# A change to a kernel

A Trainium2 kernel in raw Bass. Each change is traced through the code before it is run; then its result is given, and at the end why.

## The inputs

From the reference program:

~~~python
D_MODEL = 1024
BATCH = 1
SEQ = 256
DEPTH = 2
GRID_W = 64
CTX_LEN = 256
N_MIXERS = 3
HEAD_DIM = 64
ROPE_BASE = 10000.0
ROPE_PAIRS_PER_AXIS = HEAD_DIM // 4
Q_BLOCK = 128
NORM_EPS = 1e-6
NEG_INF = -1e30
DIFF_HEADS = D_MODEL // (2 * HEAD_DIM)
NA_HEADS = D_MODEL // HEAD_DIM
NA_KH_MAX = 8
NA_KW = 16
SWA_HEADS = D_MODEL // HEAD_DIM
SWA_KV_HEADS = SWA_HEADS // 4
SWA_WINDOW = 128
D_FF = 2816
CONV_W = 3
N_LAYERS_A = (DEPTH + N_MIXERS - 1) // N_MIXERS
N_LAYERS_B = (DEPTH + N_MIXERS - 2) // N_MIXERS
N_LAYERS_C = (DEPTH + N_MIXERS - 3) // N_MIXERS
N_BRANCH = 4
BRANCH_WIDTH = D_MODEL // N_BRANCH
NSA_HEADS = BRANCH_WIDTH // HEAD_DIM
NSA_CMP_LEN = 32
NSA_CMP_STRIDE = 16
NSA_CMP_HIDDEN = 2 * HEAD_DIM
NSA_SEL_LEN = 64
NSA_N_SEL = 16
NSA_WINDOW = 512
NSA_FORCE_BONUS = 1.0e4
POOL_WINDOWS = (2, 4, 8, 16)
POOL_GROUP = BRANCH_WIDTH // len(POOL_WINDOWS)
CONV_WIDTH = 3
FOX_HEADS = BRANCH_WIDTH // HEAD_DIM
ROPE_THETA = 500000.0
ROPE_DIM = HEAD_DIM // 4
def setup_inputs(seed=0):
    out = dict(first_inputs(seed))
    for name, value in second_inputs(seed + 1).items():
        if name != "x":
            out[name + "_2"] = value
    return out
def setup_inputs(seed=0):
    import zlib
    import numpy as np
    out = dict(_drawn_inputs(seed))
    spreads = {}
    factors = {'cmp_pos_2': 4.752, 'cmp_b1_2': 23.454, 'cmp_b2_2': 8.0}
    for name, (base, spread) in spreads.items():
        noise = np.random.default_rng([zlib.crc32(name.encode()), seed]).standard_normal(out[name].shape)
        drawn = base * np.exp(spread * noise) if base else spread * noise
        out[name] = __import__('jax').numpy.asarray(drawn.astype(out[name].dtype))
    for name, factor in factors.items():
        out[name] = (out[name] * factor).astype(out[name].dtype)
    return out
~~~

## The kernel

This version passes the check below. Parts that the changes do not touch are left out, as marked.

~~~python
from contextlib import ExitStack
import concourse.bass as bass
import numpy as np
from concourse import mybir
F32 = mybir.dt.float32
F32R = mybir.dt.float32r
U32 = mybir.dt.uint32
ALU = mybir.AluOpType
ACT = mybir.ActivationFunctionType
AX = mybir.AxisListType.X
P = 128
D = 1024
DT = 8
FF = 2816
FT = 22
HALF_FT = 11
# ... lines 17 to 19 left out
UNIT = 2048
# ... lines 21 to 41 left out
def small_plan():
    at, n = {}, 0
# ... lines 44 to 48 left out
        at[name] = n
        n += w
    return at, n
SM, NSM = small_plan()
SMALL_CUT = SM["fconv"]
def const_plan():
    at, n = {}, 0
# ... lines 56 to 59 left out
        at[name] = n
        n += w
    return at, n
CO, NCO = const_plan()
CONST_CUT = 130
LATE = {"c2": 0, "s2": 256, "causal": 512, "icnt": 640, "cb2v": 1152, "poolw": 1280, "w2": 1792}
NLATE = 2304
def constants():
# ... lines 68 to 72 left out
    def put(name, a):
        a = np.asarray(a, np.float32)
        to, at = (late, LATE) if name in LATE else (c, CO)
        to[:, at[name]:at[name] + a.shape[1]] = a
# ... lines 77 to 106 left out
    at_row = lambda a: 1.0 * (p % 32 == a)
    rows = [[on * at_row(1), on * (at_row(0) - at_row(1)), on * (at_row(2) + at_row(3))]
            for on in (1.0 * (p % 64 < 32), 1.0 * (p % 64 >= 32))]
# ... lines 110 to 119 stand in the diff
    keys, every, runs = [], [], []
    def add(key, pool_every=1, run=True):
        keys.append(key)
        every.append(pool_every)
        if run:
            runs.append(key)
    def add_ada(b, k):
# ... lines 127 to 141 stand in the diff
        add_ada(2, k)
        run_ada(2, k)
    for i in range(2, 4):
        add(("wo", 0, i), 1000, run=False)
# ... lines 146 to 152 stand in the diff
        add_ada(4, m)
    for j in range(HALF_FT):
        add(("up", 0, HALF_FT + j), 2)
    for m in range(DT):
        add(("down", 0, 1, m), 2)
    for i in (4, 5, 6, 7, 0, 1, 2, 3):
        add(("qkv", 1, i), 1000)
        if i == 5:
            for k in range(ada_units(5)):
                add_ada(5, k)
    for i in range(8, 12):
        add(("qkv", 1, i), 1)
    for i in range(4):
# ... lines 166 to 172 stand in the diff
            add(("down", 1, half, m), 1000)
    for l in range(2):
        for i in (2, 0, 1, 3, 4, 5, 6):
# ... lines 176 to 185 left out
        for n in range(2, 4):
            for j in range(4):
                add(("in", l, 15 + 4 * MERGE_ORDER[n] + j), 1)
# ... lines 189 to 198 stand in the diff
UNIT_OF = {k: n for n, k in enumerate(KEYS)}
NU = len(KEYS)
def unit_shape(key):
    kind, l = key[0], key[1]
    if kind == "ada":
        return 1, 2048
    if kind == "down":
        return HALF_FT, 128
    if kind == "cmp":
        return 16, 128
    if kind == "qkv" and key[2] >= 8:
# ... lines 210 to 217 left out
def unit_products(key):
# ... lines 219 to 225 left out
    if kind == "qkv" and key[2] >= 8:
        return 4 if key[2] % 2 else 1
    if kind == "qkv":
        return 1 if l == 1 and key[2] < 4 else 2
    if key in (("wo", 1, 3), ("out", 0, 3), ("out", 1, 3)):
        return 2
    if kind in ("wo", "up"):
        return 2 if l == 0 else 1
    return 1
SHAPE = [unit_shape(k) for k in KEYS]
# ... lines 236 to 238 left out
    GEMM_BEFORE[key_] = gemm_count
    gemm_count += unit_products(key_)
def product(key, j=0):
# ... lines 242 to 247 stand in the diff
    on_pool = [[False, v in SPLIT_AT and SPLIT_AT[v] % POOL_EVERY[v] == 0] for v in range(NU)]
    count = {False: 0, True: 0}
    value = []
    for v in range(NU):
        if v not in SPLIT_AT:
            value.append(None)
            continue
# ... lines 255 to 266 left out
NORM_AT = {n: a for a, n in enumerate(NORM_T)}
# ... lines 268 to 284 left out
def split_base(n):
    return DT * sum(SPLIT_HALVES[:SPLIT_NORMS.index(n)])
def bass_two_block_decoder(nc, wstream, first, small, consts, late, rpb, xin, out):
    ctx = ExitStack()
    with ctx:
        def sb(name, shape, dt=F32, stack=ctx):
            return stack.enter_context(nc.sbuf_tensor(name, shape, dt))
        def sem(name):
            return ctx.enter_context(nc.semaphore(name))
# ... lines 294 to 296 left out
        RAW = sb("RAW", [P, 3, UNIT])
# ... lines 298 to 301 left out
        TMP = sb("TMP", [P, 10, 512])
        CB = sb("CB", [P, DT, 32])
# ... lines 304 to 311 left out
        ONES = sb("ONES", [P, 2])
        Q, K, V, HH, HL = [None] * 2, [None] * 2, [None] * 2, [None] * 2, [None] * 2
        with ExitStack() as scope:
            Q[0] = sb("Q0", [P, DT, 512], F32, scope)
            K[0] = sb("K0", [P, DT, 512], F32, scope)
            V[0] = sb("V0", [P, 4, D], F32, scope)
            JUNK = sb("JUNK", [P, P], F32, scope)
            PP = sb("PP", [P, 7, 512], F32, scope)
# ... lines 320 to 326 stand in the diff
            V[1] = sb("V1", [P, 4, D], F32, scope)
            BI = sb("BI", [P, 2, 2, 16, 64], F32, scope)
            BR = sb("BR", [P, 2, 16, 64], F32, scope)
            PA = sb("PA", [P, 4, 512], F32, scope)
        LATEC = sb("LATEC", [P, NLATE])
        with ExitStack() as scope:
            HHL = sb("HHL", [P, 2, FT, 256], F32R, scope)
# ... lines 334 to 351 left out
        NB, AB = bank[6], bank[7]
# ... lines 353 to 360 left out
        ONE32, FILL = PP[:, 1, 0:32], PP[:, 2, :]
        IDENT = const_at("ident", 0, 128)
        ONE, MHALF = ONES[:, 0:1], ONES[:, 1:2]
# ... lines 364 to 371 left out
        d_small, d_const, d_tables, d_late, d_out = (
            sem(n) for n in ("d_small", "d_const", "d_tables", "d_late", "d_out"))
        d_x = [sem(f"d_x{a}") for a in range(2)]
        d_first = [sem(f"d_first{a}") for a in range(6)]
        strip_mm, strip_sb = (sem(n) for n in ("strip_mm", "strip_sb"))
        f_mm, f_row, f_sel, f_par, f_gain = (sem(n) for n in ("f_mm", "f_row", "f_sel", "f_par", "f_gain"))
# ... lines 378 to 384 stand in the diff
            sem(n) for n in ("x_res", "x_low", "x_sq", "x_sq_v", "sq_acc", "sq_sum", "g_pair"))
        ms_done, rs_done, rs_bc = (sem(n) for n in ("ms_done", "rs_done", "rs_bc"))
        n_scaled, n_hi, n_shift, n_lo_v, n_lo_p = (
            sem(n) for n in ("n_scaled", "n_hi", "n_shift", "n_lo_v", "n_lo_p"))
        qk_sb, rot_v, rot_c, v_sb = (sem(n) for n in ("qk_sb", "rot_v", "rot_c", "v_sb"))
        att_qk, att_mask, att_max, att_exp, att_r, att_tr, att_pt, att_pv, att_o = (
            sem("att_" + n) for n in ("qk", "mask", "max", "exp", "r", "tr", "pt", "pv", "o"))
        mix_v, mix_p, o_sq, o_ms, o_rs, o_norm, o_tr, o_hi, o_lo = (
            sem(n) for n in ("mix_v", "mix_p", "o_sq", "o_ms", "o_rs", "o_norm", "o_tr", "o_hi", "o_lo"))
        bias_sb = sem("bias_sb")
        up_aff, up_tap, up_silu, up_mul, h_hi, h_lo = (
            sem(n) for n in ("up_aff", "up_tap", "up_silu", "up_mul", "h_hi", "h_lo"))
        sb_copy, flat, flat_hi, flat_lo, cm_zero = (
            sem(n) for n in ("sb_copy", "flat", "flat_hi", "flat_lo", "cm_zero"))
        raw_hi, raw_lo, raw_copy, raw_rs, rs_kept, x_gain = (
            sem(n) for n in ("raw_hi", "raw_lo", "raw_copy", "raw_rs", "rs_kept", "x_gain"))
        last_tr, last_v, last_a = (sem(n) for n in ("last_tr", "last_v", "last_a"))
        nrot_v, nrot_c, fx_v, fx_a, fx_tr, gs_a, gs_v = (
            sem(n) for n in ("nrot_v", "nrot_c", "fx_v", "fx_a", "fx_tr", "gs_a", "gs_v"))
        cmp_mm, cmp_v, cmp_a = (sem(n) for n in ("cmp_mm", "cmp_v", "cmp_a"))
        cs_v, cs_exp, nsa_o = (sem(n) for n in ("cs_v", "cs_exp", "nsa_o"))
        g_tanh, g_v, m_tanh, pads = (sem(n) for n in ("g_tanh", "g_v", "m_tanh", "pads"))
        conv_v, pool_v, pool_mm, t_out = (sem(n) for n in ("conv_v", "pool_v", "pool_mm", "t_out"))
        z_mul, z_hi, z_lo = (sem(n) for n in ("z_mul", "z_hi", "z_lo"))
        br_v, acc_p, acc_v, acc_tr, acc_hi, acc_lo = (
# ... lines 410 to 417 stand in the diff
                for h in range(2):
                    e.wait_ge(w_lo_p if LO_ON_POOL[v - 3][h] else w_lo_v, LO_VALUE[v - 3][h])
            e.dma_start(RAW[:, v % 3, 0:size], wstream[v, :, 0:size]).then_inc(d_raw[v % 3], 16)
        def ahead(key):
            return SPLIT_AT[UNIT_OF[key]] + (3 if key[:2] == ("qkv", 0) else 2)
        def split_hi(e, u):
# ... lines 424 to 429 left out
            for h in range(2):
                a, z = cut(v, h)
                e.activation(WH[:, u % 3, a:z], RAW[:, v % 3, a:z], ACT.Copy).then_inc(w_hi, 1)
        def split_lo(e, u, pool):
# ... lines 434 to 436 left out
            for h in range(2):
                if LO_ON_POOL[v][h] == pool:
                    a, z = cut(v, h)
                    e.wait_ge(w_hi, 2 * u + h + 1)
                    e.tensor_tensor(WL[:, u % 3, a:z], RAW[:, v % 3, a:z], WH[:, u % 3, a:z].bitcast(F32),
                                    ALU.subtract).then_inc(w_lo_p if pool else w_lo_v, 1)
        def weights(key):
            v = UNIT_OF[key]
# ... lines 445 to 447 left out
        def wait_weights(e, v, k):
            nk = SHAPE[v][0]
            for h, first in enumerate((0, (nk + 1) // 2)):
                if k == first:
                    e.wait_ge(w_lo_p if LO_ON_POOL[v][h] else w_lo_v, LO_VALUE[v][h])
        def mm3(e, o, lh, ll, rh, rl, start, stop):
            e.matmul(o, lh, rh, start=start, stop=False)
            e.matmul(o, lh, rl, start=False, stop=False)
# ... lines 456 to 462 stand in the diff
            e.wait_ge(d_raw[v % 3], 16 * (v // 3 + 1))
# ... lines 464 to 489 stand in the diff
        def pe_ada_turn(e, b):
            e.wait_ge(ada_row, b)
            for q in range(4):
                mm = e.transpose(AB[:, q * P:q * P + P], TMP[:, 9, q * P:q * P + P], IDENT)
            mm.then_inc(ada_fin, 1)
        def dve_ada_halves(e, b):
            t = 32 + 8 * (b - 5)
            to = ADA[:, 1, t:t + 8, :].rearrange("p (c q) v -> p c q v", c=2)
            part = AB[:, :].rearrange("p (q k c s) -> p k c q s", q=4, k=2, c=2)
            bias = small_at("adab", 48 + t, 8).rearrange("p (c q) -> p c q", c=2).unsqueeze(3)
            e.wait_ge(ada_fin, b)
            e.tensor_tensor(to, part[:, 0, :, :, 0:2], bias.to_broadcast([P, 2, 4, 2]), ALU.add).then_inc(ada_half, 1)
            e.wait_ge(ada_half, b - 4)
            e.tensor_tensor(to, part[:, 1, :, :, 0:2], to, ALU.add).then_inc(ada_par, 1)
        def dve_ada(e, b):
            if b >= 5:
                dve_ada_halves(e, b)
                return
            l, t = b // 3, 16 * (b % 3)
            bias = small_at("adab", 48 * l + t, 16).rearrange("p (j q) -> p j q", j=4).unsqueeze(3)
            e.wait_ge(ada_fin, b)
            e.tensor_tensor(ADA[:, l, t:t + 16, :].rearrange("p (j q) v -> p j q v", j=4),
                            AB[:, :].rearrange("p (q j s) -> p j q s", q=4, j=4)[:, :, :, 0:2],
                            bias.to_broadcast([P, 4, 4, 2]), ALU.add).then_inc(ada_par, 1)
        def dve_gain(e, l, which):
            p = 1 if which == 0 else 4
            g = small_at("nmix" if which == 0 else "nffn", 8 * l, 8).unsqueeze(2).to_broadcast([P, 8, 2])
            e.wait_ge(ada_par, ada_done(l, p))
# ... lines 518 to 523 left out
        def pe_first(e, j):
            if j == 0:
                e.wait_ge(c_silu, 1)
# ... lines 527 to 534 left out
        def act_first_row(e, j):
# ... lines 536 to 538 left out
            e.activation(TMP[:, 9, 0:256], AB[:, 0:256], ACT.Copy).then_inc(f_row, 1)
# ... lines 540 to 614 left out
        def pe_strip_sums(e):
            e.wait_ge(c_zero, 1)
            for n in (512, 512, 512, 256):
                pe_constant(e, bank[0], n)
            e.wait_ge(c_zero, 4)
# ... lines 620 to 625 left out
        def dve_strips(e):
            e.wait_ge(strip_mm, 1)
            e.tensor_copy(PP[:, 0, :], NB[:, :]).then_inc(strip_sb, 1)
# ... lines 629 to 642 left out
        def dve_mean(e, n):
# ... lines 644 to 653 left out
            sums = NB[:, 0:nt] if n == 0 else NB[:, 0:64 * nt:64]
            e.tensor_scalar(MS[:, 0:nt], sums, 1.0 / D, EPS, ALU.mult, ALU.add).then_inc(ms_done, 1)
        def rs_columns(n):
            return 4 if n == 5 else NORM_T[n] // P
        def pool_rsqrt(e, n):
# ... lines 659 to 662 left out
            e.tensor_tensor(RS[:, 0:nt], MS[:, 0:nt], MHALF.to_broadcast([P, nt]), ALU.pow).then_inc(rs_done, 1)
# ... lines 664 to 678 left out
        def dve_scale(e, n, m):
# ... lines 680 to 686 left out
            if m >= 3:
                lo, at = (n_lo_p, (m - 3) // 2) if (m - 3) % 2 else (n_lo_v, (m - 3) // 2)
                e.wait_ge(lo, base // 2 + at * H + H)
# ... lines 690 to 692 left out
        def act_norm(e, n, m, free):
# ... lines 694 to 698 left out
            elif m == 0 and n < 4:
                e.wait_ge(ada_par, ada_done(n // 2, 0 if n % 2 == 0 else 3))
# ... lines 701 to 820 left out
        QKV_ORDER = (tuple(range(8)), (4, 5, 6, 7, 0, 1, 2, 3))
# ... lines 822 to 825 left out
            return 32 + (2 * u if u < 4 else 8 + u - 4)
        def qk_slot(u):
# ... lines 828 to 834 stand in the diff
                    continue
                if u >= 3:
                    e.wait_ge(qk_sb, qk_outputs_before(l, u - 2))
                if l == 1:
                    for k in QKV_ADA.get(("qkv", 1, i), ()):
                        if k > 1:
                            pe_ada(e, 5, k)
                    if u == 7:
                        pe_ada_turn(e, 5)
                if l == 1 and i < 4:
                    pe_wide(e, ("qkv", l, i), [bank[b][:, 0:256], bank[b][:, 256:512]], 256, NH, NL, nothing)
                else:
                    outs = [bank[b][:, :], bank[b + 1][:, :]]
                    if u == 0:
                        pe_high_first(e, n, ("qkv", l, i), outs, 512, False)
# ... lines 850 to 859 stand in the diff
            key, pr, kh = ("qkv", l, 8 + i), i // 2, i % 2
            v, wh, wl = weights(key)
            for t in range(4):
# ... lines 863 to 866 left out
                if i == 2 and t == 3:
                    e.wait_ge(ada_par, 5 if l else 1)
# ... lines 869 to 876 left out
        def act_qkv(e, l):
            for u, i in enumerate(QKV_ORDER[l]):
                key = ("qkv", l, i)
# ... lines 880 to 883 left out
                if l == 1 and isq:
                    e.wait_ge(gemm, product(key))
                    e.activation(dst[:, 2 * i:2 * i + 2, :], pair(bank[b]), ACT.Copy, scale=scale).then_inc(qk_sb, 1)
                else:
                    for j in range(2):
                        m = 2 * (i % 4) + j
                        o = bank[b + j]
                        e.wait_ge(gemm, product(key, j))
                        if l == 1:
# ... lines 893 to 895 left out
                            continue
                        n = 2 * u + j
                        e.activation(dst[:, m, 256:512], o[:, 256:512], ACT.Copy, scale=scale).then_inc(qk_sb, 1)
                        if n >= 4:
                            e.wait_ge(rot_v, 3 * (n - 4) + 1)
# ... lines 901 to 907 stand in the diff
            for i in range(4):
                key = ("qkv", l, 8 + i)
                for t in range(4 if i % 2 else 0):
                    if i == 3 and t < 2:
                        (act_na_exp if l else act_diff_exp)(e, t)
                    e.wait_ge(gemm, product(key, t))
                    e.activation(V[l][:, t, 256 * (i - 1):256 * (i - 1) + 512], bank[4 * (i // 2) + t],
                                 ACT.Copy).then_inc(v_sb, 1)
                if l == 1 and i == 2:
# ... lines 917 to 924 stand in the diff
                    n, m = 2 * u + j, 2 * (i % 4) + j
                    a, s = TMP[:, n % 4, 0:256], TMP[:, n % 4, 256:512]
# ... lines 927 to 930 left out
                    e.wait_ge(rot_v, 3 * n + 1)
                    e.tensor_tensor(s, s, const_at("s1", 0, 256), ALU.mult).then_inc(rot_v, 1)
# ... lines 933 to 940 stand in the diff
                split_lo(e, ahead(("qkv", l, i)), True)
                dst = Q[0] if i < 4 else K[0]
# ... lines 943 to 950 left out
            for i in range(3):
                split_lo(e, ahead(("qkv", l, 8 + i)), True)
# ... lines 953 to 967 left out
        def pe_out_turn(e, h):
            e.wait_ge(o_norm, h + 1)
            if h == 0:
                e.wait_ge(ada_par, 2)
            else:
                e.wait_ge(o_lo, h)
            for q in range(4):
                mm = e.transpose(AB[:, q * P:q * P + P], TMP[:, 7 + h % 2, q * P:q * P + P], IDENT)
# ... lines 976 to 1046 left out
        def act_diff(e):
            e.wait_ge(rot_c, 16)
            for n in range(DIFF_STEPS):
                for age, j in each_step(n, 12, 32):
                    h, qt, k0, nk = diff_job(j)
                    if age == 12 and qt == 3:
                        e.wait_ge(o_tr, h + 1)
                        if h == 0:
                            e.wait_ge(gemm, product(("qkv", 0, 11), 1))
                            e.wait_ge(lam_v, 7)
                        e.activation(NH[:, h, :], AB[:, :], ACT.Copy, scale=LAMV[:, 1:2]).then_inc(o_hi, 1)
# ... lines 1058 to 1108 left out
        def pool_diff(e):
            for n in range(DIFF_STEPS):
                for age, j in each_step(n, 12, 32):
                    h, qt, k0, nk = diff_job(j)
                    if age == 3 and j in POOL_MIX:
                        p0, p1 = diff_p(j, 0)[:, 0:nk], diff_p(j, 1)[:, 0:nk]
                        e.wait_ge(att_r, 2 * j + 2)
                        e.tensor_tensor(p1, p1, STAT[:, j % 8, 6:7].to_broadcast([P, nk]), ALU.mult).then_inc(mix_p, 1)
                        e.wait_ge(mix_p, 2 * POOL_MIX.index(j) + 1)
# ... lines 1118 to 1209 left out
        def act_na(e):
            for n in range(NA_STEPS):
# ... lines 1212 to 1221 left out
                if 0 <= p < 16:
                    m, qt = na_pair(p)
                    e.wait_ge(att_pv, PV1 + p + 1)
                    if p == 0:
                        e.wait_ge(gemm, product(("qkv", 1, 11), 1))
# ... lines 1227 to 1272 left out
        def pe_wo(e, l):
            T, n = (512, 1) if l == 0 else (256, 3)
            for i in range(4):
# ... lines 1276 to 1286 left out
                else:
# ... lines 1288 to 1294 left out
                        pe_both(e, ("wo", 1, 2), bank[4:6], (0, 1), range(DT), nothing).then_inc(gemm, 1)
                    else:
                        e.wait_ge(x_res, x_ready(3, 1))
# ... lines 1298 to 1303 stand in the diff
            if l == 0:
# ... lines 1305 to 1311 stand in the diff
                if (l, i) != (1, 3):
                    split_hi(e, ahead(("wo", l, i)))
# ... lines 1314 to 1327 left out
        def dve_wo(e, l):
            T = 512 if l == 0 else 256
            for i in range(4):
                if (l, i) != (1, 3):
                    split_lo(e, ahead(("wo", l, i)), False)
                if i == 0:
                    e.wait_ge(ada_par, ada_done(l, 2))
                for j in range(2):
                    if l == 0:
                        e.wait_ge(gemm, product(("wo", l, i), j))
                        dve_residual(e, l, 2, 2 * i + j, T, bank[qk_slot(i) + j])
                    else:
                        e.wait_ge(gemm, product(("wo", l, i), j if i == 3 else 0))
# ... lines 1341 to 1352 left out
        def up_banks(l, jj):
            if l == 0:
                b = 2 * (jj % 3)
                return [bank[b], bank[b + 1]]
            return [bank[jj % 6][:, 0:256], bank[jj % 6][:, 256:512]]
# ... lines 1358 to 1361 left out
        def chunks(l):
            return [(c, range(HALF_FT * c, HALF_FT * c + HALF_FT)) for c in range(2)] if l == 0 else [(0, range(FT))]
        def pe_ffn(e, l):
            T, ring = (512, 3) if l == 0 else (256, 6)
            for c, js in chunks(l):
                for jj, j in enumerate(js):
                    U = 22 * l + j
                    if jj >= ring:
                        e.wait_ge(up_tap, 4 * (U - ring) + 4)
                    elif c == 1:
# ... lines 1372 to 1388 stand in the diff
                        pe_high_first(e, 1 + 2 * l, ("up", l, j), outs, T, l == 1)
                    else:
                        pe_wide(e, ("up", l, j), outs, T, NH, NL, nothing)
                pe_down(e, l, c)
        def pe_down(e, l, c):
            T, nj, U0 = (512, HALF_FT, HALF_FT * c) if l == 0 else (256, FT, 22)
            for m in range(DT):
# ... lines 1396 to 1406 left out
                for half in range(nj // HALF_FT):
                    v, wh, wl = weights(("down", l, c if l == 0 else half, m))
                    for k in range(HALF_FT):
                        kk = half * HALF_FT + k
# ... lines 1411 to 1426 left out
        def act_gate(e, l, U):
            jj = U % HALF_FT if l == 0 else U - 22
# ... lines 1429 to 1431 left out
            if l == 0:
                e.wait_ge(up_mul, U + 1)
                if U >= HALF_FT:
                    e.wait_ge(gemm, product(("down", 0, 0, 7)))
                e.activation(HH[0][:, jj, :], acc_tile(l, U, 0), ACT.Copy).then_inc(h_hi, 1)
        def act_ffn(e, l):
            for c, js in chunks(l):
                for jj, j in enumerate(js):
                    U, key = 22 * l + j, ("up", l, j)
                    split_hi(e, ahead(key))
                    if jj:
                        act_gate(e, l, U - 1)
                    for s in range(2):
                        col = 44 * l + j + FT * s
                        e.wait_ge(gemm, product(key, s) if l == 0 else product(key))
                        if U >= 3:
                            e.wait_ge(h_lo, U - 2)
                        e.activation(acc_tile(l, U, s), up_banks(l, jj)[s][:, :], ACT.Identity,
                                     scale=small_at("fconv", (3 * l + 1) * 44 + j + FT * s),
                                     bias=small_at("fconvb", col)).then_inc(up_aff, 1)
                    if l == 0 and c == 0 and jj == 7:
                        act_ada_row(e, 3)
                    if l == 0 and c == 1 and jj == 1:
                        act_ada_row(e, 4)
                    if l == 1 and jj == 4:
                        act_ada_row(e, 6)
# ... lines 1458 to 1472 left out
        def dve_ffn(e, l):
            T = 512 if l == 0 else 256
# ... lines 1475 to 1480 stand in the diff
                    for s in range(2):
                        o3 = up_banks(l, jj)[s][:, :].rearrange("p (n w) -> p n w", n=T // 256)
# ... lines 1483 to 1490 left out
                    if l == 0 and jj == (9 if c == 0 else 3):
                        dve_ada(e, 3 + c)
                    if l == 1 and jj == 6:
                        dve_ada(e, 6)
                dve_gate(e, l, 22 * l + js[-1])
                for m in range(DT):
                    last = (l, m) == (1, DT - 1)
# ... lines 1498 to 1506 stand in the diff
                        e.wait_ge(ada_par, ada_done(l, 5))
                    e.wait_ge(gemm, product(key))
# ... lines 1509 to 1517 left out
        def pool_gate(e, l, U):
            jj = U % HALF_FT if l == 0 else U - 22
            e.wait_ge(h_hi, U + 1)
            e.tensor_tensor(HL[l][:, jj, :], acc_tile(l, U, 0), HH[l][:, jj, :].bitcast(F32),
                            ALU.subtract).then_inc(h_lo, 1)
        def pool_ffn(e, l):
            for c, js in chunks(l):
                for jj, j in enumerate(js):
                    split_lo(e, ahead(("up", l, j)), True)
                    if jj:
# ... lines 1528 to 1574 left out
        RAW_UNITS = ("kc", "qn", "kn")
# ... lines 1576 to 1579 left out
        RING = [("kc", 2, raw_copy, 1), ("qn", 0, raw_copy, 2), ("kn", 1, raw_copy, 3), ("qf", 5, sb_copy, 2),
# ... lines 1581 to 1589 left out
        def pe_ring_free(e, l, name):
            r = RING_AT[name]
            if r >= 2:
                _, _, s, value = RING[r - 2]
# ... lines 1594 to 1634 left out
        def dve_raw_out(e, l, name):
            at = RAW_UNITS.index(name)
# ... lines 1637 to 1639 left out
            e.wait_ge(gemm, product(unit_key(l, name)))
# ... lines 1641 to 1679 left out
        def act_prep(e, l, name):
            split_hi(e, ahead(unit_key(l, name)))
            e.wait_ge(gemm, product(unit_key(l, name)))
# ... lines 1683 to 1687 left out
        def act_out_of(e, l, name, dst, scale=1.0):
            e.wait_ge(gemm, product(unit_key(l, name)))
# ... lines 1690 to 1712 left out
        def act_head(e, l):
            split_hi(e, ahead(unit_key(l, "va")))
            split_hi(e, ahead(unit_key(l, "vb")))
            e.wait_ge(gemm, product(unit_key(l, "vb"), 1))
# ... lines 1717 to 1739 left out
        def dve_head(e, l):
# ... lines 1741 to 1744 left out
            for kind in range(2):
                for par in range(2):
                    ps = slice(64 * par, 64 * par + 64)
                    src = bass.AP(KC[:, :, :].tensor, 64 * par * 512 + kind * 256 + par, [[512, 64], [2, 16], [16, 15]])
                    at = SM["cpos"] + (2 * l + kind) * 16
# ... lines 1750 to 1787 left out
        def pool_head(e, l):
            if l == 0:
                e.wait_ge(d_late, 16)
                e.wait_ge(gemm, product(("down", 1, 1, 7)))
# ... lines 1792 to 1814 left out
        def act_compress_up(e, l):
            for kind in range(2):
                split_hi(e, ahead(("cmp", l, kind)))
                e.wait_ge(gemm, product(("cmp", l, kind)))
# ... lines 1819 to 1845 left out
        def dve_compress_sum(e, l):
# ... lines 1847 to 1855 left out
            e.tensor_copy(hw[:, :, 0:15], CH2[:, 16:31].unsqueeze(1).to_broadcast([P, 4, 15])).then_inc(cmp_v, 1)
# ... lines 1857 to 1862 left out
        def dve_compress_down(e, l):
# ... lines 1864 to 1874 left out
            for h in range(4):
                ps = slice(32 * h, 32 * h + 15)
                at = LATE["cb2v"] + 64 * l
                e.scalar_tensor_tensor(out=VCB[ps, 64 * h:64 * h + 64], in0=bank[7][ps, 384:448], scalar=0.5,
                                       in1=LATEC[ps, at:at + 64], op0=ALU.mult, op1=ALU.add).then_inc(cmp_v, 1)
# ... lines 1880 to 2033 left out
        def dve_cmp_soft(e, l, qt):
# ... lines 2035 to 2046 left out
            e.tensor_tensor(e15, s3, nm.unsqueeze(2).to_broadcast([P, 4, 15]), ALU.add).then_inc(cs_v, 1)
        def dve_cmp_weigh(e, l, qt):
# ... lines 2049 to 2058 left out
            e.tensor_tensor(e15, e15, r.unsqueeze(2).to_broadcast([P, 4, 15]), ALU.mult).then_inc(cs_v, 1)
# ... lines 2060 to 2084 left out
        GATE_ORDER = (1, 2, 0, 3)
# ... lines 2086 to 2089 left out
        def act_gates(e, l, i):
            at = GATE_ORDER.index(i)
# ... lines 2092 to 2095 left out
            if at >= 2:
                e.wait_ge(g_v, 4 * l + at - 1)
            e.activation(gate_tile(i), ring_bank(f"g{i}")[:, :], ACT.Tanh, scale=0.5).then_inc(g_tanh, 1)
        def dve_gates(e, l, i):
            at = GATE_ORDER.index(i)
            lo_prep(e, l, f"g{i}", False)
            e.wait_ge(g_tanh, 4 * l + at + 1)
# ... lines 2103 to 2107 left out
        def dve_gated(e, l, n, src, zf):
            e.wait_ge(g_v, 4 * l + GATE_ORDER.index(n) + 1)
# ... lines 2110 to 2173 left out
        def dve_conv_u(e, l):
            e.wait_ge(sb_copy, copied(l, "conv_x"))
            e.wait_ge(gemm, product(unit_key(l, "conv_c")))
# ... lines 2177 to 2226 left out
        def act_merge(e, l, n, j):
            key = unit_key(l, f"m{n}{j}")
            split_hi(e, ahead(key))
            for q in range(2 if j % 2 else 0):
                a = 2 * (j // 2) + q
                e.wait_ge(gemm, product(key, q))
# ... lines 2233 to 2305 left out
        def act_split_sum(e, l, mp):
            if mp == 0:
                e.wait_ge(gemm, product(unit_key(l, "m33"), 1))
# ... lines 2309 to 2315 left out
        def dve_branch(e, l, n):
            if n < 3:
                split_lo(e, ahead(branch_key(l, n)), False)
            for mp in range(4):
                v = 16 * l + 4 * n + mp + 1
                msl, b, x = M[:, n % 2, 2 * mp:2 * mp + 2, :], pair(bank[4 + mp]), wide2(TMP[:, XT[mp], :])
                e.wait_ge(gemm, product(branch_key(l, n), mp))
# ... lines 2323 to 2403 left out
        def dve_out(e, l):
            for i in range(4):
                if i < 3:
                    split_lo(e, ahead(("out", l, i)), False)
                if i == 3:
                    for m in (6, 7):
                        x = X[:, m, 0:256]
                        e.wait_ge(gemm, product(("out", l, i), m - 6))
# ... lines 2412 to 2419 left out
                e.wait_ge(gemm, product(("out", l, i)))
# ... lines 2421 to 2622 left out
        def pe_piece(e, u, k):
            v, wh, wl = weights(("qkv", 0, u))
# ... lines 2625 to 2645 left out
                for u, k in behind:
                    pe_piece(e, u, k)
        def act_start(e):
# ... lines 2649 to 2655 stand in the diff
            e.activation(LAMV[:, 4:6], LAMV[:, 2:4], ACT.Exp).then_inc(lam_exp, 1)
            for j in range(DT):
                act_first_row(e, j)
# ... lines 2659 to 2663 left out
        def dve_start(e):
            e.memset(FILL, 1.0).then_inc(c_zero, 1)
            e.memset(ONES[:, 0:1], 1.0).then_inc(c_zero, 1)
            e.memset(ONES[:, 1:2], -0.5).then_inc(c_zero, 1)
# ... lines 2668 to 2674 stand in the diff
                t = TMP[:, 8, 64 * j:64 * j + 64]
                e.tensor_tensor(t, lamv(128 * j), lamv(128 * j + 64), ALU.mult).then_inc(lam_v, 1)
                e.wait_ge(lam_v, 2 * j + 1)
                e.tensor_reduce(LAMV[:, 2 + j:3 + j], t, AX, ALU.add, negate=False).then_inc(lam_v, 1)
# ... lines 2679 to 2689 left out
            e.wait_ge(lam_exp, 1)
            e.tensor_tensor(LAMV[:, 6:7], LAMV[:, 5:6], LAMV[:, 4:5], ALU.subtract).then_inc(lam_v, 1)
            e.wait_ge(lam_v, 5)
# ... lines 2693 to 2698 stand in the diff
            pool_norm_lo(e, 0, 3)
            split_lo(e, 1, True)
            split_lo(e, 2, True)
            pool_norm_lo(e, 0, 5)
            pool_norm_lo(e, 0, 7)
        NORM_FREE = {0: 0, 1: product(("wo", 0, 3), 1), 2: product(("up", 0, 21), 1), 3: product(("wo", 1, 3), 1),
                     5: product(("up", 1, 21)), 6: product(("out", 0, 3), 1)}
# ... lines 2706 to 2720 left out
        def _(e):
# ... lines 2722 to 2747 left out
        def _(e):
# ... lines 2749 to 2755 left out
            e.wait_ge(gemm, product(("down", 0, 1, 7)))
# ... lines 2757 to 2774 left out
        def _(e):
# ... lines 2776 to 2801 left out
        def _(e):
# ... lines 2803 to 2823 left out
        def _(e):
# ... lines 2825 to 2839 left out
def pack_weights(v):
# ... lines 2841 to 2844 left out
    for n, key in enumerate(KEYS):
# ... lines 2846 to 2866 left out
        elif kind == "down":
            _, _, c, m = key
# ... lines 2869 to 2889 left out
def pack_small(v, late):
    s = np.zeros((P, NSM), np.float32)
    def put(name, a, off=0):
        to, at = (late, LATE) if name in LATE else (s, SM)
# ... lines 2894 to 2953 left out
~~~

## The check

Each version is built for the chip and then run in the instruction-level simulator with its race detector on. The run must end, and the outputs must be finite and agree with the reference within bounds. A version can fail by a data race, a semaphore race, a deadlock, NaN or inf, wrong values, a read of memory that it has not written, or a refusal by the build. The simulator fills memory that was never written with NaN and refuses most reads of bytes that still belong to an earlier tile.

## Change 1, to the kernel above

~~~diff
--- before.py
+++ after.py
@@ -110,10 +110,15 @@
     rows.append([-at_row(3), at_row(3) - at_row(2), at_row(0) + at_row(1)])
     put("rows", np.stack(sum(rows, []), 1))
     return c, late
-UP_ADA = {("up", 0, 0): (0, 1, 2, 3), ("up", 0, 2): (4,), ("up", 0, 3): (5,), ("up", 0, 4): (6,), ("up", 0, 5): (7,)}
-QKV_ADA = {("qkv", 1, 4): (0, 1, 2), ("qkv", 1, 5): (3,)}
-JOINT_ADA = {("up", 0, HALF_FT + 1): (7,)}
-LATE_ADA = {("up", 1, 0): (0, 1, 2), ("up", 1, 1): (3,)}
+FIRST_ADA = {3: (0,), 4: (1,), 5: (2, 3), 6: (4, 5), 9: (6,), 10: (7,)}
+FIRST_SUMMED = {1: (0,), 2: (1,)}
+FIRST_ON_PE = {5: (2, 3), 6: (4, 5)}
+UP_ADA = {("up", 0, 0): (0, 1, 2, 3)}
+UP_SUMMED = {1: 4, 3: 5, 5: 6, 7: 7}
+QKV_ADA = {("qkv", 1, 4): (0, 1, 2, 3)}
+LATE_ADA = {("up", 1, 0): (0, 1, 2, 3)}
+SUMMED = {1: (0, 1, 6, 7), 3: (4, 5, 6, 7), 4: tuple(range(8))}
+JOINT_AT = {("qkv", 0, 9): 1, ("up", 0, 8): 3, ("up", 0, HALF_FT + 1): 4}
 def ada_units(b):
     return 8 if b < 5 else 4
 def unit_orders():
@@ -127,15 +132,12 @@
         add(("ada", b, k), run=False)
     def run_ada(b, k):
         runs.append(("ada", b, k))
-    late_ada = iter(range(DT))
-    for i in range(8):
-        add(("qkv", 0, i), 1 if i < 3 else 2)
-        for _ in range((0, 0, 0, 2, 2, 2, 1, 1)[i]):
-            k = next(late_ada)
+    for i in range(12):
+        add(("qkv", 0, i), 1 if i < 3 or i >= 8 else 2)
+        for k in FIRST_ADA.get(i, ()):
             add_ada(1, k)
+        for k in FIRST_ON_PE.get(i, ()):
             run_ada(1, k)
-    for i in range(4):
-        add(("qkv", 0, 8 + i), 1)
     for i in range(2):
         add(("wo", 0, i), 1, run=False)
     for k in range(DT):
@@ -146,7 +148,7 @@
     runs += [("wo", 0, i) for i in range(4)]
     for j in range(HALF_FT):
         add(("up", 0, j), 2)
-        for k in {1: range(4), 2: (4,), 3: (5,), 4: (6,), 5: (7,)}.get(j, ()):
+        for k in {1: range(4), 2: (4,), 4: (5,), 6: (6,), 8: (7,)}.get(j, ()):
             add_ada(3, k)
     for m in range(DT):
         add(("down", 0, 0, m), 2)
@@ -166,7 +168,7 @@
         add(("wo", 1, i), 1000)
     for j in range(FT):
         add(("up", 1, j), 1000)
-        for k in {0: (0, 1, 2), 1: (3,)}.get(j, ()):
+        for k in {0: (0, 1, 2, 3)}.get(j, ()):
             add_ada(6, k)
     for m in range(DT):
         for half in range(2):
@@ -189,10 +191,13 @@
             add(("br", l, MERGE_ORDER[n]), 1)
         for i in range(4):
             add(("out", l, i), 1)
-    for name, at, b in (("up", UP_ADA, 3), ("qkv", QKV_ADA, 5), ("up", LATE_ADA, 6), ("up", JOINT_ADA, 4)):
+    for at, b in ((UP_ADA, 3), (QKV_ADA, 5), (LATE_ADA, 6)):
         for key, ks in at.items():
             r = runs.index(key)
             runs[r:r] = [("ada", b, k) for k in ks]
+    for key, b in JOINT_AT.items():
+        r = runs.index(key)
+        runs[r:r] = [("joint", b)]
     return keys, every, runs
 MERGE_ORDER = (1, 2, 0, 3)
 KEYS, POOL_EVERY, RUNS = unit_orders()
@@ -242,6 +247,12 @@
     return GEMM_BEFORE[key] + j + 1
 def product_end(v):
     return GEMM_BEFORE[KEYS[v]] + unit_products(KEYS[v])
+ADA_ACC = {}
+acc_count = 0
+for b_, ks_ in SUMMED.items():
+    for k_ in ks_:
+        acc_count += 1 if b_ == 4 else 2
+        ADA_ACC["ada", b_, k_] = acc_count
 SPLIT_UNITS = [v for v, k_ in enumerate(KEYS) if k_[0] != "ada"]
 SPLIT_AT = {v: u for u, v in enumerate(SPLIT_UNITS)}
 def lo_plan():
@@ -320,7 +331,7 @@
         with ExitStack() as scope:
             HH[0] = sb("HH0", [P, HALF_FT, 512], F32R, scope)
             HL[0] = sb("HL0", [P, HALF_FT, 512], F32R, scope)
-            WSUM = sb("WSUM", [P, 2048], F32, scope)
+            WSUM = sb("WSUM", [P, 2, 2048], F32, scope)
         with ExitStack() as scope:
             Q[1] = sb("Q1", [P, DT, 256], F32, scope)
             K[1] = sb("K1", [P, DT, 512], F32, scope)
@@ -378,7 +389,8 @@
         d_raw = [sem(f"d_raw{i}") for i in range(3)]
         d_bias = sem("d_bias")
         w_hi, w_lo_v, w_lo_p, gemm = (sem(n) for n in ("w_hi", "w_lo_v", "w_lo_p", "gemm"))
-        c_silu, c_zero, lam_v, lam_exp = (sem(n) for n in ("c_silu", "c_zero", "lam_v", "lam_exp"))
+        c_silu, c_zero, cb_zero, lam_v, lam_exp = (
+            sem(n) for n in ("c_silu", "c_zero", "cb_zero", "lam_v", "lam_exp"))
         ada_row, ada_fin, ada_half, ada_par, ada_acc, amod = (
             sem(n) for n in ("ada_row", "ada_fin", "ada_half", "ada_par", "ada_acc", "amod"))
         x_res, x_low, x_sq, x_sq_v, sq_acc, sq_sum, g_pair = (
@@ -410,8 +422,8 @@
             sem(n) for n in ("br_v", "acc_p", "acc_v", "acc_tr", "acc_hi", "acc_lo"))
         def load_unit(e, v):
             size = SHAPE[v][0] * SHAPE[v][1]
-            if v >= 3 and KEYS[v - 3][:2] == ("ada", 4):
-                e.wait_ge(ada_acc, KEYS[v - 3][2] + 1)
+            if v >= 3 and KEYS[v - 3] in ADA_ACC:
+                e.wait_ge(ada_acc, ADA_ACC[KEYS[v - 3]])
             elif v >= 3 and v - 3 not in SPLIT_AT:
                 e.wait_ge(gemm, product(KEYS[v - 3]))
             elif v >= 3:
@@ -456,7 +468,7 @@
             return e.matmul(o, ll, rh, start=False, stop=stop)
         def pe_ada(e, b, k):
             v = UNIT_OF["ada", b, k]
-            if k == 0 and b == 1:
+            if b == 1 and k == 2:
                 e.wait_ge(f_par, DT)
             elif k == 0:
                 e.wait_ge(ada_par, b - 1)
@@ -464,26 +476,39 @@
             for j in range(4):
                 c = k if b < 5 else 2 * k + j // 2
                 mm = e.matmul(AB[32 * j:32 * j + 32, :], CB[:, c, :], RAW[:, v % 3, 512 * j:512 * j + 512],
-                              start=k == 0, stop=k == ada_units(b) - 1)
+                              start=k == (2 if b == 1 else 0), stop=k == ada_units(b) - 1)
             mm.then_inc(gemm, 1)
-        def dve_ada_step(e, k):
-            v = UNIT_OF["ada", 4, k]
+        def weight_sums(b):
+            if b == 1:
+                return [t.rearrange("p a n -> p (a n)") for t in (PP[:, 3:7, :], TMP[:, 4:8, :])]
+            return [WSUM[:, c, :] for c in range(1 if b == 4 else 2)]
+        def dve_ada_step(e, b, k):
+            v = UNIT_OF["ada", b, k]
+            sums = weight_sums(b)
+            at = ADA_ACC["ada", b, k] - len(sums)
             e.wait_ge(d_raw[v % 3], 16 * (v // 3 + 1))
-            if k == 0:
-                e.tensor_scalar(WSUM[:, :], RAW[:, v % 3, :], CB[:, k, 0:1], None, ALU.mult).then_inc(ada_acc, 1)
-                return
-            e.wait_ge(ada_acc, k)
-            e.scalar_tensor_tensor(out=WSUM[:, :], in0=RAW[:, v % 3, :], scalar=CB[:, k, 0:1], in1=WSUM[:, :],
-                                   op0=ALU.mult, op1=ALU.add).then_inc(ada_acc, 1)
-        def pe_ada_joint(e):
-            e.wait_ge(ada_par, 3)
-            e.wait_ge(ada_acc, 8)
-            for j in range(4):
-                mm = e.matmul(AB[32 * j:32 * j + 32, :], ONE.to_broadcast([P, 32]), WSUM[:, 512 * j:512 * j + 512],
-                              start=True, stop=True)
+            if b == 4 and k == 0:
+                e.wait_ge(gemm, product(("joint", 3)))
+            for c, t in enumerate(sums):
+                if k == SUMMED[b][0]:
+                    e.tensor_scalar(t, RAW[:, v % 3, :], CB[:, k, c:c + 1], None, ALU.mult).then_inc(ada_acc, 1)
+                    continue
+                e.wait_ge(ada_acc, at - len(sums) + c + 1)
+                e.scalar_tensor_tensor(out=t, in0=RAW[:, v % 3, :], scalar=CB[:, k, c:c + 1], in1=t,
+                                       op0=ALU.mult, op1=ALU.add).then_inc(ada_acc, 1)
+        CBF = CB[:, :, :].rearrange("p k n -> p (k n)")
+        ONE_AT = (CBF[:, 16:48], CBF[:, 15:47])
+        def pe_ada_joint(e, b):
+            if b == 4:
+                e.wait_ge(ada_par, 3)
+            e.wait_ge(ada_acc, ADA_ACC["ada", b, SUMMED[b][-1]])
+            for c, t in enumerate(weight_sums(b)):
+                for j in range(4):
+                    mm = e.matmul(AB[32 * j:32 * j + 32, :], ONE_AT[c], t[:, 512 * j:512 * j + 512], start=b == 4,
+                                  stop=b == 4 or c == 1)
             mm.then_inc(gemm, 1)
         def act_ada_row(e, b):
-            e.wait_ge(gemm, product(("ada", b, ada_units(b) - 1)))
+            e.wait_ge(gemm, product(("joint", b) if b in SUMMED else ("ada", b, ada_units(b) - 1)))
             if b >= 2:
                 e.wait_ge(ada_fin, b - 1)
             e.activation(TMP[:, 9, :], AB[:, :], ACT.Copy).then_inc(ada_row, 1)
@@ -828,7 +853,6 @@
             return 2 * (u % 3)
         def pe_qkv(e, l):
             n = 2 * l
-            late_ada = iter(range(DT))
             for u, i in enumerate(QKV_ORDER[l]):
                 b = qk_slot(u)
                 if l == 0 and u < 3:
@@ -850,10 +874,12 @@
                     else:
                         pe_wide(e, ("qkv", l, i), outs, 512, NH, NL, nothing)
                 if l == 0:
-                    for _ in range((0, 0, 0, 2, 2, 2, 1, 1)[i]):
-                        pe_ada(e, 1, next(late_ada))
+                    for k in FIRST_ON_PE.get(i, ()):
+                        pe_ada(e, 1, k)
             for i in range(4):
                 if l == 0 and i == 1:
+                    pe_ada_joint(e, 1)
+                if l == 0 and i == 2:
                     pe_ada_turn(e, 1)
                 pe_values(e, l, i)
         def pe_values(e, l, i):
@@ -901,7 +927,6 @@
                             e.wait_ge(rot_c, n - 3)
                         e.activation(TMP[:, n % 4, 0:256], o[:, 0:256], ACT.Copy, scale=scale).then_inc(qk_sb, 1)
                 if l == 0 and i == 7:
-                    act_ada_row(e, 1)
                     split_hi(e, ahead(key))
                 if l == 1 and u == 5:
                     act_ada_row(e, 5)
@@ -917,8 +942,13 @@
                     e.activation(STAT[:, 11, 16:17], ONE, ACT.Exp)
                 if i < 3:
                     split_hi(e, ahead(key))
+                if l == 0 and i == 0:
+                    act_ada_row(e, 1)
         def dve_qkv(e, l):
             for u, i in enumerate(QKV_ORDER[l]):
+                if l == 0:
+                    for k in FIRST_SUMMED.get(i, ()):
+                        dve_ada_step(e, 1, k)
                 split_lo(e, ahead(("qkv", l, i)), False)
                 dst = Q[0] if i < 4 else K[0]
                 for j in range(2 if l == 0 else 0):
@@ -933,8 +963,12 @@
                     e.wait_ge(rot_v, 3 * n + 2)
                     e.wait_ge(rot_c, n + 1)
                     e.tensor_tensor(dst[:, m, 0:256], dst[:, m, 0:256], s, ALU.add).then_inc(rot_v, 1)
-            dve_ada(e, 1 if l == 0 else 5)
+            if l == 0:
+                dve_ada_step(e, 1, 6)
+                dve_ada_step(e, 1, 7)
             for i in range(3):
+                if i == (1 if l == 0 else 0):
+                    dve_ada(e, 1 if l == 0 else 5)
                 split_lo(e, ahead(("qkv", l, 8 + i)), False)
         def pool_qkv(e, l):
             for u, i in enumerate(QKV_ORDER[l]):
@@ -1298,6 +1332,7 @@
                         pe_wide(e, ("wo", 1, 3), [bank[0][:, 0:256], bank[1][:, 0:256]], 256, NH, NL, nothing)
                 if (l, i) == (1, 3):
                     pe_ada(e, 6, 0)
+                    pe_ada(e, 6, 1)
                 for m in range(2 * i - 2, 2 * i):
                     if m >= 0:
                         pe_sums(e, n, m)
@@ -1305,7 +1340,7 @@
                 pe_ada(e, 3, 0)
             pe_sums(e, n, 6)
             pe_sums(e, n, 7)
-            pe_ada(e, 6 if l else 3, 1)
+            pe_ada(e, 6 if l else 3, 2 if l else 1)
         def act_wo(e, l):
             n = 1 + 2 * l
             for i in range(4):
@@ -1372,17 +1407,19 @@
                         e.wait_ge(x_res, 16 + 4 * jj + 8)
                     outs = [b[:, :] for b in up_banks(l, jj)]
                     if l == 0 and c == 0:
-                        for k in UP_ADA.get(("up", 0, jj), ()):
-                            if k > 1:
-                                pe_ada(e, 3, k)
+                        if jj == 0:
+                            pe_ada(e, 3, 2)
+                            pe_ada(e, 3, 3)
+                        if jj == 8:
+                            pe_ada_joint(e, 3)
                         if jj == 9:
                             pe_ada_turn(e, 3)
                     if l == 0 and c == 1 and jj == 1:
-                        pe_ada_joint(e)
+                        pe_ada_joint(e, 4)
                     if l == 0 and c == 1 and jj == 3:
                         pe_ada_turn(e, 4)
-                    if l == 1 and j < 2:
-                        pe_ada(e, 6, 2 + j)
+                    if l == 1 and j == 0:
+                        pe_ada(e, 6, 3)
                     if l == 1 and j == 6:
                         pe_ada_turn(e, 6)
                     if j == 0:
@@ -1475,6 +1512,8 @@
             for c, js in chunks(l):
                 for jj, j in enumerate(js):
                     U, key = 22 * l + j, ("up", l, j)
+                    if l == 0 and j in UP_SUMMED:
+                        dve_ada_step(e, 3, UP_SUMMED[j])
                     split_lo(e, ahead(key), False)
                     if jj:
                         dve_gate(e, l, U - 1)
@@ -1498,9 +1537,9 @@
                     for half in range(1 if l == 0 else 2):
                         key = ("down", l, c if l == 0 else half, m)
                         if l == 0 and c == 0 and m == 0:
-                            dve_ada_step(e, 0)
+                            dve_ada_step(e, 4, 0)
                         if l == 0 and c == 0 and m < DT - 1:
-                            dve_ada_step(e, m + 1)
+                            dve_ada_step(e, 4, m + 1)
                         if not (last and half):
                             split_lo(e, ahead(key), False)
                     if m == 0:
@@ -2649,7 +2688,7 @@
             for m in range(0, DT, 2):
                 act_square(e, 0, m)
             e.wait_ge(d_small, 16)
-            e.wait_ge(c_zero, 5)
+            e.wait_ge(cb_zero, 2)
             e.activation(CB[:, :, 0:2].rearrange("p k v -> p v k"),
                          small_at("c", 0, 16).rearrange("p (v k) -> p v k", v=2), ACT.Silu).then_inc(c_silu, 1)
             e.wait_ge(lam_v, 4)
@@ -2668,7 +2707,6 @@
             e.memset(ONE32, 1.0).then_inc(c_zero, 1)
             for m in range(1, DT, 2):
                 dve_square(e, m)
-            e.memset(CB[:, :, :], 0.0).then_inc(c_zero, 1)
             e.wait_ge(d_small, 16)
             lamv = lambda a: SMALL[:, SM["lam"] + a:SM["lam"] + a + 64]
             for j in range(2):
@@ -2693,6 +2731,9 @@
             e.tensor_scalar(LAMV[:, 0:1], LAMV[:, 6:7], -LAM_INIT, None, ALU.add).then_inc(lam_v, 1)
             e.tensor_scalar(LAMV[:, 1:2], small_at("subln", 0), 1.0 - LAM_INIT, None, ALU.mult).then_inc(lam_v, 1)
         def pool_start(e):
+            e.memset(CB[:, :, :], 0.0).then_inc(cb_zero, 1)
+            e.wait_ge(cb_zero, 1)
+            e.memset(CB[:, 0, 16:17], 1.0).then_inc(cb_zero, 1)
             pool_rsqrt(e, 0)
             pool_norm_lo(e, 0, 1)
             split_lo(e, 0, True)
~~~

### Trace

1. Hunks in order.
- The ADA tables are rewritten: block 1 has units 0, 1, 6, 7 summed on Vector and 2..5 on PE, block 3 has 4..7 summed, and block 4 is all summed. Runs gain `("joint", b)`.
- The key orders move ada units in `qkv` 0, `up` 0 and `up` 1.
- `ADA_ACC` is new. `WSUM` doubles to 16384 bytes, and `cb_zero` is a new semaphore.
- `load_unit` waits on `ADA_ACC`.
- `pe_ada` starts block 1 at k=2. `dve_ada_step`, `pe_ada_joint` and `act_ada_row` are generalised over PP 3..6, TMP 4..7, WSUM, CB and AB (bank 7).
- In qkv the PE calls, row, turn and `dve_ada(1)` move later.
- In wo and ffn, block 6 and block 3 calls move, and `UP_SUMMED` steps are added.
- The CB memset moves to Pool and sets column 16 to 1.0.

2. Counts. `ADA_ACC` is 2, 4, 6, 8 for block 1, 10, 12, 14, 16 for block 3, and 17..24 for block 4. For b=1, k=1, `at` is 2, so c=0 waits 1 and c=1 waits 2, each the increment of its own earlier write. For b=1, k=7, `at` is 6 and the waits are 5 and 6. For b=4, k=1, `at` is 17 and the wait is 17. The code issues 0, 1, 6, 7, then 4..7, then 0..7, so every value matches. The Vector read-after-write, which the Trainium skill's VectorE page says needs a semaphore, has one.

3. Block 1 load order: qkv0..3 are v=0..3, ada0 4, qkv4 5, ada1 6, qkv5 7, ada2 8, ada3 9, qkv6 10, ada4 11, ada5 12, qkv7 13, qkv8 14, qkv9 15, ada6 16, qkv10 17, ada7 18, qkv11 19. Is there a cycle?
- First: Vector at i=1 takes ada0 (load 4 needs 1), then splits unit 4. At i=2 it takes ada1 (load 6 needs 3, split at i=0), then splits unit 5 (v=7, needing 4).
- Middle: at i=4 the split of unit 7 needs load 13. Load 12 before it needs ada3 from PE after unit 5. PE unit 5 needs split 5 and the evacuation of unit 2, both earlier than the blocked instructions.
- At i=5 the split of unit 8 (v=14) needs ada4 after PE unit 6, whose weights and bank also come from earlier work.
- Last: ada6 (load 16 needs 13), ada7 (load 18 needs 15), then unit 11 (load 19 needs 16). No cycle appears.

4. Tail of block 1. Is row, turn, finish circular? PE runs values(0), then joint, waiting for `ada_acc` 8. Vector reaches 8 before its value loop. ACT at i=0 splits unit 11, then waits for the joint product. PE runs values(1) and the turn. Vector at i=1 runs `dve_ada`, and PE waits `ada_par` 1 at i=2, t=3 before bank 7. `dve_ada(1)` needs only the turn, issued before values(2). It completes.

5. Gemm numbering. `("joint", 1)` stands before `("qkv", 0, 9)`, matching PE's call at i=1. Joint 3 stands before `("up", 0, 8)`, joint 4 before `up` 12, and each call site matches. For blocks 3 and 6, units 0..3 stand before `up` 0; PE issues 0, 1, 2 or 0, 1, then the rest at jj=0. The visible fall-through of `unit_products` gives 1; lines 219 to 225 are left out.

6. PSUM. Block 1 starts with k=2 `start=True`, then 3, 4, 5 and the joint with `start=False`. Does another write hit bank 7 in between? q/k slots use banks 0..5, and values(0) and (1) use 0..3. Block 3 holds bank 7 from wo to jj=8, while `up_banks` reaches 0..5 and sums use bank 6. The `has_written` bits therefore survive as the PSUM page requires.

7. The one-hot operand. `CBF[:,16:48]` has its 1 at output row 0; `CBF[:,15:47]` puts it at row 1. Both also span CB[:,1,0:2], which only reaches rows 16..18. Readers take `[..., 0:2]` of 32. The extra rows are finite. For b=4 only c=0 runs, so row 1 becomes 0, where formerly it copied variant 0. Is variant 1 of block 4 needed? The old value was not variant 1's product either, and layer 1's wo and ffn run T=256, so one variant is used. No change in the result.

8. Scratch in block 1. Do PP 3..6 and TMP 4..7 have live readers? The first write follows Vector's unit 0 rotation, which waits for ACT's copy of a product over every NH/NL tile, so norm 0 is finished. Rotation uses TMP 0..3 and the row uses TMP 9. Attention's first exps come at ACT i=3, after ACT waited for values(1), which PE runs after the joint. The reads are ordered.

9. WSUM. The scope holds 22528+22528+16384=61440 bytes, under the first scope's 64000, so the peak does not grow. Its second half covers bytes 53248..61440: old PP rows, BI, and BR from 57344. PP is dead by up j=1, since wo products follow attention. Is BR filled during layer 0's FFN? The rpb load and its waits are left out. A printed wait for `product(("down", 0, 1, 7))` stands in an engine block and would cover such a load, but its target is not shown. Block 4's first write to WSUM waits for `product(("joint", 3))`, closing the write-after-read.

10. Block 3 order: up1, ada0..3, up2, ada4, up3, up4, ada5, up5, up6, ada6, up7, up8, ada7, up9. Vector at j=1 takes ada4, then splits up3; at j=7 ada7, then up9. Load up2 needs ada1, issued at the end of wo; ada4 needs ada2, issued at jj=0 before its products. Joint 3 at jj=8 needs Vector's j=7 start, ACT's row follows its j=7 copies, and PE's turn is at jj=9. No cycle.

11. Block 6: up0, ada0..3, up1. Load up1 now needs ada1, and PE issues `pe_ada(e, 6, 1)` right after `wo` 3, ahead of the sums. up2 needs ada2 and up3 needs ada3, both issued before up0's products.

12. CB zeroing. Pool's two memsets are separated by `wait_ge(cb_zero, 1)`; ACT waits 2 before silu, and PE follows through `c_silu`. Printed `c_zero` waits ask at most 4, which Vector still reaches. An unseen wait for 5 would hang, but none is printed.

13. Weighing. Counts, load cycles, banks and row selection all close. The riskiest new access is the second half of `WSUM` against BR, closed if the bias load follows the `product(("down", 0, 1, 7))` wait. Otherwise it could be a data race. The forecast is a pass.

Verdict before the run: it passes the check (chance of passing: 77 in 100).

### Result

The version passed the check. It also gave the right result on a Trainium2 chip.

## Why change 1 passed

A near version deadlocked:

~~~text
DeadlockException: Deadlock detected!
simulate(): machine quiescent with 35 timeline(s) still parked — deadlock:
  core 0 I-3555: parked on SemWait { wait: SyncWait { sync_type: semaphore, id: 124, ant_name: Some("w_hi"), wait_mode: sem_ge_imm, wait_value: Some(11), wait_reg: None }, receive_overhead_ns: 7 }
  core 0 I-6400: parked on SemWait { wait: SyncWait { sync_type: semaphore, id: 154, ant_name: Some("qk_sb"), wait_mode: sem_ge_imm, wait_value: Some(10), wait_reg: None }, receive_overhead_ns: 35 }
[cut]
~~~

From that version to this one:

~~~diff
--- before.py
+++ after.py
@@ -111,7 +111,7 @@
     put("rows", np.stack(sum(rows, []), 1))
     return c, late
-FIRST_ADA = {3: (0, 1), 4: (2, 3), 5: (4, 5), 9: (6,), 10: (7,)}
-FIRST_SUMMED = {2: (0,), 3: (1,)}
-FIRST_ON_PE = {4: (2, 3), 5: (4, 5)}
+FIRST_ADA = {3: (0,), 4: (1,), 5: (2, 3), 6: (4, 5), 9: (6,), 10: (7,)}
+FIRST_SUMMED = {1: (0,), 2: (1,)}
+FIRST_ON_PE = {5: (2, 3), 6: (4, 5)}
 UP_ADA = {("up", 0, 0): (0, 1, 2, 3)}
 UP_SUMMED = {1: 4, 3: 5, 5: 6, 7: 7}
~~~

The place most easily broken is the load ring in layer 0's qkv. `load_unit` refills slot `v % 3` only after unit v-3 is consumed. Loads go in order, and Vector both sums ada units and splits weights. At turn i it splits unit i+3, because `ahead` adds 3.

In the near version, qkv5 was v=9, after ada1 (v=5) and qkv4 (v=6). Vector's turn i=2 splits qkv5 and needs its `w_hi`. The first half waits for 2*5+0+1 = 11, the printed value. That high split needs load 9, which follows load 8. Load 8 waits until ada1 is summed, and `FIRST_SUMMED` placed ada1 at i=3, behind the blocked split. That closes a cycle. Which engine I-3555 belongs to is not printed, so it is likely a low split of this unit. The `qk_sb` wait for 10 is likely a consequence.

Here `FIRST_ADA` puts ada0 at v=4, qkv4 at 5, ada1 at 6 and qkv5 at 7. Load 7 needs only ada0, summed at i=1. Load 9, before qkv6 at v=10, needs ada1, summed at i=2 before i=3 splits qkv6. `FIRST_SUMMED = {1: (0,), 2: (1,)}` keeps each sum ahead of the split that needs it. The rule comes from the code.

The trace in hindsight. Step 3 decided it: it numbers the units from v=0 to v=19 and follows Vector at i=1 and i=2, which is where the near version closes its cycle. It did not spell out that load 9 needs ada1, but it placed that sum at i=2. Step 5 leaned on the left-out part of `unit_products`, step 7 inferred from T=256 that one variant of block 4 is used, and step 9 left open the bias load into BR. The clean race check settles step 9 for the simulator only. The correct chip output shows no harm on that run.

To carry over. When units in an in-order load ring are moved or given to another consumer, number them and check that each unit's consumer is issued, on its own queue, before any instruction that needs a load at or after the one reusing its slot.
